# A change to a kernel

A Trainium2 kernel in raw Bass for eight cores. Each change is traced through the code before it is run; then its result is given, and at the end why.

## The inputs

From the reference program:

~~~python
D_MODEL = 1024
BATCH = 1
SEQ = 512
DEPTH = 2
D_MIX = D_MODEL
GLA_HEADS = 4
GLA_DK = 64
GLA_DV = 128
GLA_WIDTH = GLA_HEADS * GLA_DV
GLA_KEY_WIDTH = GLA_HEADS * GLA_DK
GLA_GATE_RANK = 16
GLA_GATE_TEMP = 16.0
GLA_CHUNK = 64
MLA_HEADS = 4
MLA_NOPE = 128
MLA_ROPE = 64
MLA_QK = MLA_NOPE + MLA_ROPE
MLA_DV = 128
MLA_WIDTH = MLA_HEADS * MLA_DV
MLA_Q_RANK = 256
MLA_KV_RANK = 128
ROPE_THETA = 10000.0
Q_BLOCK = 128
EPS = 1e-6
IN_SPLITS = (GLA_KEY_WIDTH, GLA_KEY_WIDTH, GLA_WIDTH, GLA_GATE_RANK, GLA_WIDTH,
             MLA_Q_RANK, MLA_KV_RANK, MLA_ROPE, MLA_WIDTH)
D_IN = sum(IN_SPLITS)
DEPTH_2 = 1
HEAD_DIM = 64
DIL_GROUPS = ((128, 1), (512, 4), (2048, 16))
N_GROUPS = 3
HEADS_PER_GROUP = 4
N_ATTN_HEADS = N_GROUPS * HEADS_PER_GROUP
ATTN_W = N_ATTN_HEADS * HEAD_DIM
ATTN_OUT_W = HEADS_PER_GROUP * HEAD_DIM
BLK = 128
SGU_CHUNK = 128
SGU_GROUPS = 4
SGU_W = 512
SGU_GROUP_W = SGU_W // SGU_GROUPS
N_BRANCH = 2
MEM_LEN = 256
MEM_HEADS = 4
def setup_inputs(seed=0):
    out = dict(first_inputs(seed))
    for name, value in second_inputs(seed + 1).items():
        if name != "x":
            out[name + "_2"] = value
    return out
def setup_inputs(seed=0):
    import zlib
    import numpy as np
    out = dict(_drawn_inputs(seed))
    spreads = {}
    factors = {'b_gla_gate': 8.0,
     'gla_norm_g': 4.099,
     'mla_q_norm_g': 8.0,
     'mla_kv_norm_g': 8.0,
     'q_head_g': 8.0,
     'k_head_g': 8.0,
     'g_mix_2': 6.139,
     'b_gate_2': 3.853,
     'g_sgu_2': 8.0,
     'g_cross_2': 8.0,
     'g_mem_2': 8.0,
     'g_ffn_2': 11.857}
    for name, (base, spread) in spreads.items():
        noise = np.random.default_rng([zlib.crc32(name.encode()), seed]).standard_normal(out[name].shape)
        drawn = base * np.exp(spread * noise) if base else spread * noise
        out[name] = __import__('jax').numpy.asarray(drawn.astype(out[name].dtype))
    for name, factor in factors.items():
        out[name] = (out[name] * factor).astype(out[name].dtype)
    return out
~~~

## The kernel

This version passes the check below. Parts that the changes do not touch are left out, as marked.

~~~python
from contextlib import ExitStack
import numpy as np
import concourse.bass as bass
from concourse import mybir
ALU = mybir.AluOpType
ACT = mybir.ActivationFunctionType
F32 = mybir.dt.float32
F32R = mybir.dt.float32r
I32 = mybir.dt.int32
U32 = mybir.dt.uint32
AX_X = mybir.AxisListType.X
N_CORES = 8
P = 128
S = 512
D = 1024
T = S // P
DK = D // P
# ... lines 18 to 37 left out
DIRECT = ('q2', 'u', 'g', 'bs', 'ba', 'wo2', 'qc', 'oc', 'gu', 'dn')
# ... lines 39 to 42 left out
KEPT = 3 * P
# ... lines 44 to 47 left out
FFN = FF // FFW
FOLDS = 3
HRING = 6
RRING = 3
MORE_SLOTS = 4
LATE_SLOTS = 6
LAST_SLOTS = 8
TEMP_SLOTS = 3
FFN_SLOTS = 4
OLD_SLOTS = 2
EARLY_SLOTS = 4
RING_SLOTS = 12
OWN_RING = 4
UNIT = 1024
# ... lines 62 to 67 stand in the diff
GAINS = [("q_head_g", "q_head_g", 1), ("k_head_g", "k_head_g", 1), ("norm_g", "norm", DK), ("mla_q_norm_g", "mq", 2),
         ("mla_kv_norm_g", "mkv", 1), ("gla_norm_g", "gla", 1), ("b_gla_gate", "bg", 2), ("g_mix_2", "mix", DK),
         ("b_gate_2", "bgate", 16), ("g_sgu_2", "sgu", 4), ("g_cross_2", "cross", DK), ("g_mem_2", "mem", DK),
         ("g_ffn_2", "ffn", DK)]
LAYERED = 7
def alibi_slopes():
    def pow2(n):
        start = 2.0 ** (-8.0 / n)
        return [start ** (i + 1) for i in range(n)]
    s = pow2(8) + pow2(16)[0::2][:4]
    return np.array(sorted(s, reverse=True), np.float32).reshape(3, 4)
SEMAPHORES = [
    "act_exp", "act_sq", "alpha_exp", "alpha_in", "angles", "attn_bias", "c_copied", "c_hi", "c_norm",
# ... lines 81 to 89 left out
    "v_copied", "vm_copied", "vmem_copied", "w_hi", "w_split", "w_split_dve", "w_used", "ws_masked",
    "wst_copied", "x", "x_half", "x_hi", "x_rs", "x_split", "x_squares", "xn", "xn_act", "y_hi", "y_split", "ya", "yc", ] + [f"w_raw{slot}" for slot in range(RRING + MORE_SLOTS + LATE_SLOTS + LAST_SLOTS + TEMP_SLOTS + OLD_SLOTS + FFN_SLOTS + RING_SLOTS - T) if
     slot != RRING + MORE_SLOTS + LATE_SLOTS + LAST_SLOTS + TEMP_SLOTS + OLD_SLOTS + 1]
def weight_units():
    units, blocks = [], {}
    def stream(key, pieces, row0, k_tiles, n, per=2):
        ids = []
        for k0 in range(0, k_tiles, per):
            kk = min(per, k_tiles - k0)
            ids.append((len(units), kk))
            units.append((kk, n, [(name, l, row0 + k0 * P, col, width) for name, l, col, width in pieces]))
        blocks[key] = ids
    for l in range(DEPTH):
# ... lines 103 to 111 left out
        for part_, r in (("wog", 0), ("wom", 512)):
            for b in range(2):
                stream((part_, l, b), [("w_out", l, b * 512, 512)], r, 4, 512)
# ... lines 115 to 133 left out
    for part_ in range(1, 3):
        stream(("vc", part_), values, (part_ + 1) * D // 4, DK // 4, 512)
    for b in range(2):
        stream(("oc", b), [("w_o_cross_2", 0, b * 512, 512)], 0, 4, 512)
    def ffn_in(i):
        stream(("gu", i), [("w_gate_up_2", 0, g * FF + i * FFW, FFW) for g in range(2)], 0, DK, 512)
    def ffn_out(i, halves=range(2)):
        for b in halves:
            stream(("dn", i, b), [("w_down_2", 0, b * 512, 512)], i * FFW, 2, 512)
    ffn_in(0)
    ffn_in(1)
    for i in range(2, FFN):
        ffn_in(i)
        ffn_out(i - 2)
    for b in range(2):
        ffn_out(FFN - 2, [b])
        ffn_out(FFN - 1, [b])
# ... lines 151 to 157 stand in the diff
        self.marks[key] = (sem, self.value[sem])
        return self.marks[key]
class Engine:
    def __init__(self, counts, sems, engine):
        self.counts, self.sems, self.engine = counts, sems, engine
        self.seen, self.last = {}, (None, 0)
    def wait_ge(self, sem, value):
        if value > self.seen.get(id(sem), 0):
            self.engine.wait_ge(sem, value)
            self.seen[id(sem)] = value
    def mark(self, sem, *key, frees=None, by=1):
        name, value = self.counts.add(sem, (sem,) + key, by)
        self.last = (self.sems[name], value)
        if frees is not None:
            self.counts.readers.setdefault(frees, []).append(self.counts.marks[(sem,) + key])
        return by
    def raises(self, key, frees=None):
        return self.sems[key[0]], self.mark(*key, frees=frees)
def program(nc, ctx, known, a, out):
    c = Counts(known)
    sems = {name: ctx.enter_context(nc.semaphore(name)) for name in SEMAPHORES}
    def done(*key):
        if known is None:
            return None, 0
        name, value = known.marks[key]
        return sems[name], value
    def at(*key):
        return done(*key)[1]
    def sb(name, shape, dt=F32):
        return ctx.enter_context(nc.sbuf_tensor(name, shape, dt))
    ident = sb("ident", [P, P])
    fold = sb("fold", [P, OWN])
    with ExitStack() as here:
        w_rings = here.enter_context(nc.sbuf_tensor("w_rings", [P, 2 * HRING, UNIT], F32))
    w_hi = sb("w_hi", [P, HRING, UNIT], F32R)
    w_lo = sb("w_lo", [P, HRING, UNIT], F32R)
    w_raw = sb("w_raw", [P, RRING, UNIT])
# ... lines 195 to 207 left out
    def kb(v):
        return int(v * KB)
    FIRST_AT, X_AT, A_AT = kb(-58), kb(-48), kb(-32)
    def place(name, shape, at, dt=F32):
        with ExitStack() as here:
            if at > FIRST_AT:
                here.enter_context(nc.sbuf_tensor(name + "_pad", [P, (at - FIRST_AT) // 4], F32))
            return here.enter_context(nc.sbuf_tensor(name, shape, dt))
# ... lines 216 to 266 left out
    u_t = place("u_t", [P, 4, OWN], kb(41.5))
    stage = place("stage", [P, AW // 2], kb(42.5))
    folded = place("folded", [P, FOLDS, 256], kb(46.5))
    ident_rs = place("ident_rs", [P, P], kb(50))
    sv = place("sv", [P, SGW], kb(50.5))
    w_st = place("w_st", [P, 4, OWN], kb(52.5))
    sg_b = place("sg_b", [P, 4, OWN], kb(15))
    mixed = place("mixed", [P, 4, OWN], kb(54.5))
    run_hl = place("run_hl", [P, 2, DK, P], kb(0), F32R)
    gate = place("gate", [P, 16, OWN], kb(57.5))
    part = place("part", [P, 8, OWN], kb(61.5))
    mix_own = place("mix_own", [P, DK, OWN], kb(65))
    pct = place("pct", [P, 4, P], kb(65))
    yc = place("yc", [P, CH, OWN], kb(67))
# ... lines 281 to 286 stand in the diff
    sv_sq = place("sv_sq", [P, SGW], kb(13))
    km_t = place("km_t", [P, 4, MEM], 0)
    v_mem = place("v_mem", [P, 2, 512], kb(4))
    qc_t = place("qc_t", [P, 4, OWN], kb(8))
    pc = place("pc", [P, 2, MEM], kb(9))
    ya = place("ya", [P, 2, OWN], kb(11))
    pad_keys = place("pad_keys", [P, 2, KEYS], kb(53))
    dist_work = place("dist_work", [P, 3, KEYS], kb(57))
    mem_sq = place("mem_sq", [P, D], kb(46.5))
    mem = place("mem", [P, 2, D], X_AT + kb(4))
    g_fin = place("g_fin", [P, D], X_AT + kb(4))
    f_silu = place("f_silu", [P, 2, OWN], X_AT + kb(8))
    f_prod = place("f_prod", [P, 3, 2, OWN], X_AT + kb(8.5))
    w_more = place("w_more", [P, MORE_SLOTS, UNIT], kb(73))
    w_temp = place("w_temp", [P, TEMP_SLOTS, UNIT], kb(53))
    w_late = place("w_late", [P, LATE_SLOTS, UNIT], kb(16))
    w_early = place("w_early", [P, EARLY_SLOTS, UNIT], kb(45))
    a_raw = place("a_raw", [P, LAST_SLOTS, UNIT], A_AT)
# ... lines 305 to 312 left out
    def tile_columns(t):
        half_, odd = divmod(t, 2)
        return slice(half_ * 2 * P + odd, (half_ + 1) * 2 * P, 2)
# ... lines 316 to 319 left out
    def half_columns(ap, l, half_):
        if l == 0:
            return ap[:, half_ * 2 * P:(half_ + 1) * 2 * P]
        return ap.rearrange("p (g c) -> p g c", c=4)[:, :, 2 * half_:2 * half_ + 2]
# ... lines 324 to 336 left out
        to, six = dst.rearrange("p (t i q) -> p t i q", t=T, q=2), by_six(src).rearrange("p i j -> p j i")
# ... lines 338 to 347 left out
    def run_columns(part_):
        return part_[:, :, P:KEPT].rearrange("p k (q i) -> p k q i", q=2)[:, :, :, OWN:P].bitcast(F32)
    units, blocks = weight_units()
    n_units = len(units)
    direct = {u for key, ids in blocks.items() if key[0] in DIRECT for u, _ in ids}
    split_units = [u for u in range(n_units) if u not in direct]
    turn_of = {u: i for i, u in enumerate(split_units)}
    first_split = turn_of[blocks[("k2p",)][0][0]]
    def ring_row(u):
        n = turn_of[u]
        return n % HRING if n < first_split else (first_split + (n - first_split) % OWN_RING) % HRING
    def ring_before(u):
        n = turn_of[u]
        if n >= first_split + OWN_RING:
            return split_units[n - OWN_RING]
        return split_units[n - HRING] if n >= HRING else None
    def unit_view(ring, u, kk, n):
        return ring[:, ring_row(u), 0:kk * n].rearrange("p (k n) -> p k n", k=kk)
    slots, slot_sem = [], []
    for ring_, n_ in ((w_raw, RRING), (w_more, MORE_SLOTS), (w_late, LATE_SLOTS), (a_raw, LAST_SLOTS),
                      (w_temp, TEMP_SLOTS), (w_old, OLD_SLOTS)):
        slots += [ring_[:, s, :] for s in range(n_)]
    slots += [ring_[:, :] for ring_ in w_ffn] + [w_first[:, :]]
    slot_sem = list(range(len(slots) - 1))
    slots += [w_early[:, s, :] for s in range(EARLY_SLOTS)]
    MORE, LATE = RRING, RRING + MORE_SLOTS
    LAST = LATE + LATE_SLOTS
    TEMP = LAST + LAST_SLOTS
    OLD = TEMP + TEMP_SLOTS
    IN_FFN = OLD + OLD_SLOTS
    FIRST = IN_FFN + FFN_SLOTS
    EARLY = FIRST + 1
    slot_sem.append(IN_FFN)
    slot_sem += [LAST + s for s in range(EARLY_SLOTS)]
    slot_sem[IN_FFN + 1] = TEMP + 1
    IN_RINGS = EARLY + EARLY_SLOTS
    rows = [(first_split + i) % HRING for i in range(OWN_RING, HRING)]
    rows += [s for s in range(HRING) if s not in rows]
# ... lines 386 to 391 stand in the diff
    scored = ("psum_ready", "s", 1, MH - 1, T - 1)
    joins = {0: [(s, None, n_units) for s in range(RRING)]
             + [(EARLY + s, None, RRING + EARLY_SLOTS - 1) for s in range(EARLY_SLOTS)]}
    for u_, *joining in (
            (first_own - 22, FIRST, ("psum_ready", "hT", ("norm", 1), 1, DK // 2 - 1), last_of("wo2", 1)),
            (first_own - 3, OLD, ("gla_intra", 1, 1, 1), n_units),
            (first_own + 15, IN_FFN + 2, ("psum_ready", "pv", 1, MH - 1), n_units),
            (first_own + 16, OLD + 1, ("exps", 1, MH - 1, T - 1), n_units),
            (first_own - 4, MORE + 1, ("psum_ready", "go", 1, 1, 1), n_units),
            (first_own + 2, LATE + 1, ("psum_ready", "krT", 1, 1), last_of("v2p")),
            (first_own + 3, TEMP, ("psum_ready", "knT", 1, MH - 1), last_of("u")),
            (first_own + 4, MORE + 3, ("q_roped", 1), n_units),
            (first_own + 6, LATE + 3, scored, last_of("q2")),
            (first_own + 7, LATE + 0, scored, n_units),
            (first_own + 8, MORE + 0, scored, n_units),
            (first_own + 9, LATE + 2, scored, last_of("v2p")),
            (first_own + 10, LATE + 4, scored, last_of("v2p")),
            (first_own + 11, TEMP + 1, scored, last_of("g", 1)),
            (first_own + 12, TEMP + 2, scored, last_of("g", 3)),
            (first_own + 13, LATE + 5, ("psum_ready", "pT", 1, MH - 1, T - 1), last_of("g", 1)),
            (first_own + 14, MORE + 2, ("y_split", 1, GH + MH - 1), n_units)):
        joins[u_] = [tuple(joining)]
    joins[blocks[("kc",)][0][0] + 8] = [(LATE + s, ("psum_ready", "dv"), n_units) for s in range(1, LATE_SLOTS)]
    half_ = LAST_SLOTS // 2
    joins[first_own + JOIN_S] = [(LAST + s, ("psum_ready", "v2n", 2), n_units) for s in range(half_)]
    first_ffn = blocks[("gu", 0)][0][0]
    joins[first_ffn + JOIN_C] = [(s, ("psum_ready", "vc", 2, 1), n_units) for s in
                                 [LAST + half_ + s_ for s_ in range(half_)] + [IN_RINGS + s_ for s_ in range(2 * (HRING - OWN_RING), RING_SLOTS)]]
    for u_, *joining in (
            (first_ffn + JOIN_A, TEMP, ("psum_ready", "bs", 1), n_units),
            (first_ffn + JOIN_A + 1, TEMP + 2, ("psum_ready", "wo2", 1), n_units),
            (first_ffn + JOIN_B, IN_FFN, ("psum_ready", "cs"), n_units),
            (first_ffn + JOIN_B + 1, IN_FFN + 3, ("psum_ready", "cpT"), n_units),
            (first_ffn + JOIN_B + 2, IN_FFN + 1, ("psum_ready", "cpv"), n_units)):
        joins[u_] = joins.get(u_, []) + [tuple(joining)]
# ... lines 427 to 438 stand in the diff
        kk, n, _ = units[u]
        return slots[slot_of[u]][:, 0:kk * n]
    by_vector = {u for l in range(DEPTH) for key in (("mg", l), ("wog", l, 0), ("wog", l, 1))
                 for u, _ in blocks[key][2 if key[0] == "mg" else 0:]}
    on_dve = [u >= first_own or u in by_vector for u in range(n_units)]
    added = ([("u",)] + [("g", b) for b in range(4)] + [("bs", b) for b in range(2)]
             + [("ba", b) for b in range(2)] + [("qc",)] + [("gu", i) for i in range(FFN)])
    def folded_of(key):
        return folded[:, added.index(key) % FOLDS, :]
    def feature_tiles(ps, n=2):
        return ps.rearrange("p (f r i) -> p r f i", f=n, r=2)
    def by_two(ap):
        return ap.rearrange("p (r f) i -> p r f i", r=2)
    row, n_rows = {}, 0
    for i, (_, name, n) in enumerate(GAINS):
# ... lines 454 to 463 left out
    norms = [("norm", 0), ("norm", 1), "mix"]
    def bank(key):
        b = (known.bank if known else c.bank).get(key, 0)
# ... lines 467 to 469 left out
    def _(engine):
        pe = Engine(c, sems, engine)
        holder, count, done_units, ring = [None] * 8, [0], [0], list(range(8))
        def take(key):
            b = ring[count[0] % len(ring)]
            count[0] += 1
            if holder[b] is not None:
                for reader in (known.readers[holder[b]] if known else []):
# ... lines 478 to 486 left out
        def transposes(key, pieces, dst_n=P):
            ps = take(key)
            for j, (src, off) in enumerate(pieces):
# ... lines 490 to 492 left out
        def product(key, mode, outs, n, hi, lo, x_key=None, sel=token_tile, cols=slice(0, S), k0=0,
# ... lines 494 to 496 left out
            total = sum(kk for _, kk in blocks[key])
            k = 0
            for u, kk in blocks[key]:
                pe.wait_ge(*done("w_split", u))
                wh, wl = (unit_view(r, u, kk, n) for r in (w_hi, w_lo))
                for j in range(kk):
                    if x_key is not None:
                        pe.wait_ge(*done(*x_key, k0 + k))
                    for m in outs:
# ... lines 506 to 521 left out
                        for i, (lhs, rhs) in enumerate(pairs):
# ... lines 523 to 530 left out
                if k < total:
                    done_units[0] += 1
                    ins.then_inc(sems["w_used"], pe.mark("w_used"))
                c.marks[("w_used", u)] = c.marks[("w_used",) if k < total else ("psum_ready",) + key + (outs[-1],)]
# ... lines 535 to 537 left out
        def product_by_token(keys, tiles, hi, lo, x_key=None, k0=0, last=T - 1):
            for t in tiles:
                for key in keys:
                    ps = take(key + (t,))
                    total = sum(kk for _, kk in blocks[key])
                    k = 0
                    for u, kk in blocks[key]:
                        pe.wait_ge(*done("w_split", u))
                        wh, wl = (unit_view(r, u, kk, 512) for r in (w_hi, w_lo))
                        for j in range(kk):
                            if x_key is not None:
                                pe.wait_ge(*done(*x_key, k0 + k))
# ... lines 550 to 554 left out
                        if t == last:
                            done_units[0] += 1
                            if k < total:
                                ins.then_inc(sems["w_used"], pe.mark("w_used"))
                                c.marks[("w_used", u)] = c.marks[("w_used",)]
                    ins.then_inc(sems["psum_ready"], ready(key + (t,)))
                    if t == last:
                        c.marks[("w_used", u)] = c.marks[("psum_ready",) + key + (t,)]
        def mix_transposes(part_, t):
            per = 2 if part_ == "a" else 4
            for k in range(DK):
                if t == T - 1 and k == 0:
                    pe.wait_ge(sems["xn"], at("xn", "mix", t))
                if k == (0 if t < T - 1 else DK // 2):
                    pe.wait_ge(sems["xn_act"], at("xn_act", "mix", t))
                if len(turned[part_]) <= k // per:
                    turned[part_].append(take(("hT", "mix", part_, k // per)))
                at_ = (k % per) * (KEPT - P if part_ == "a" else P) + (P if t == T - 1 else 0)
                ins = nc.tensor.transpose(turned[part_][k // per][:, at_:at_ + P], xn[:, t, k * P:(k + 1) * P], ident[:, :])
                if t > 1 and k % per == per - 1:
                    ins.then_inc(sems["psum_ready"], ready(("hT", "mix", part_, k // per)))
        turned = {"a": [], "b": []}
        def half_transposes(l, half_):
            nm, banks = ("norm", l), []
            for t in (2 * half_, 2 * half_ + 1):
                for k in range(DK):
# ... lines 581 to 585 left out
                    if len(banks) <= k // 2:
                        banks.append(take(("hT", nm, half_, k // 2)))
                    to = banks[k // 2][:, (k % 2) * 2 * P:(k % 2 + 1) * 2 * P]
                    ins = nc.tensor.transpose(tile_in_half(to, t, l), xn[:, t, k * P:(k + 1) * P], ident[:, :])
                    if t % 2 == 1 and k % 2 == 1:
                        ins.then_inc(sems["psum_ready"], ready(("hT", nm, half_, k // 2)))
        def product_by_halves(key, l, n, hi, lo, sel, turned_behind):
            for half_ in range(2):
                banks, k = {}, 0
                for i, (u, kk) in enumerate(blocks[key]):
                    pe.wait_ge(*done("w_split", u))
                    wh, wl = (unit_view(r, u, kk, n) for r in (w_hi, w_lo))
                    for j in range(kk):
                        pe.wait_ge(*done("x_split", ("norm", l), half_, k))
                        for m in (2 * half_, 2 * half_ + 1):
# ... lines 601 to 612 left out
                    if half_ == 1:
                        if k < DK:
                            done_units[0] += 1
                            ins.then_inc(sems["w_used"], pe.mark("w_used"))
                        c.marks[("w_used", u)] = c.marks[("w_used",) if k < DK else ("psum_ready",) + key + (T - 1,)]
                    if half_ == 0 and i == turned_behind:
# ... lines 619 to 622 left out
        for l in range(DEPTH):
# ... lines 624 to 659 left out
            def gla_update(tp):
                for cc in range(2):
                    ps = take(("gu", l, tp, cc))
                    rows_ = slice(64 * cc, 64 * cc + 64)
                    for tt in range(2):
                        t = 2 * tp + tt
                        if 2 * t + cc == NCH - 1:
                            continue
# ... lines 668 to 673 left out
            def gla_out(tp):
# ... lines 675 to 688 left out
                def from_states():
                    for tt in range(2):
                        for cc in range(2):
                            ch = 4 * tp + 2 * tt + cc
                            if ch == 0:
                                continue
# ... lines 695 to 759 left out
            def mla_turn(h):
                for i in range(t0, T):
                    pe.wait_ge(*done("probs", l, h, i))
# ... lines 763 to 765 left out
            def mla_out(h):
# ... lines 767 to 771 left out
                for j in range(T):
                    pe.wait_ge(*done("probs_t", l, h, j))
# ... lines 774 to 795 left out
        def own_product(key, lhs, wait, n=512, ps=None, first=True, final=True):
            if ps is None:
                ps = take(key)
            total = sum(kk for _, kk in blocks[key])
            k = 0
            for u, kk in blocks[key]:
                pe.wait_ge(*done("w_raw", u))
                raw = raw_view(u).rearrange("p (k n) -> p k n", k=kk)
                for j in range(kk):
                    pe.wait_ge(*done(*wait(k)))
# ... lines 806 to 811 left out
                if k < total:
                    ins.then_inc(sems["w_used"], pe.mark("w_used"))
# ... lines 814 to 816 left out
        def turn(key, by=ident):
            ps = take(("T",) + key)
            pe.wait_ge(*done("folded", key))
# ... lines 820 to 830 left out
        def own_transposes(nm, b):
            ps = take(("hT", nm, b))
            pe.wait_ge(sems["own_x"], at("own_x", nm, b))
            for k in range(DK // 2):
                at_ = (b * DK // 2 + k) * P
                ins = nc.tensor.transpose(ps[:, k * OWN:(k + 1) * OWN], x[OWN_ROWS, T - 1, at_:at_ + P],
                                          ident[OWN_ROWS, OWN_ROWS])
            ins.then_inc(sems["psum_ready"], ready(("hT", nm, b)))
# ... lines 839 to 869 left out
        for b in range(4):
# ... lines 871 to 873 left out
            if b == 1:
# ... lines 875 to 880 left out
                ins.then_inc(sems["psum_ready"], ready(("mix",)))
# ... lines 882 to 895 left out
        for g in range(3):
            pe.wait_ge(*done("pt2", g))
# ... lines 898 to 979 left out
    def _(engine):
        act = Engine(c, sems, engine)
        rounded, look_ahead = [0], [LOOK]
        def round_until(n):
            while rounded[0] < min(n, n_units):
# ... lines 985 to 988 left out
                kk, n_, _ = units[u]
                act.wait_ge(*done("w_raw", u))
                if ring_before(u) is not None:
                    act.wait_ge(*done("w_used", ring_before(u)))
# ... lines 993 to 1005 left out
        def square_half(nm, t):
            act.wait_ge(*done("x_half", nm))
            nc.scalar.activation(xn[:, t, 0:D // 2], x[:, t, 0:D // 2], ACT.Square,
                accum_out=st[:, HALF:HALF + 1]).then_inc(sems["half_squares"], act.mark("half_squares", nm))
        def square_tile(nm, t, begin=0):
            act.wait_ge(*done("x", nm, t))
            nc.scalar.activation(xn[:, t, begin:D], x[:, t, begin:D], ACT.Square,
                accum_out=st[:, SS + t:SS + t + 1]).then_inc(sems["x_squares"], act.mark("x_squares", nm, t))
        def norm_squares(nm, tiles):
            round_until(first_units[1] + 1)
            for t in tiles:
                if t == T - 1:
                    square_half(nm, t)
                if t == tiles[0]:
                    act.wait_ge(*done("xn_free", nm))
                square_tile(nm, t, D // 2 if t == T - 1 else 0)
                scale_tile(nm, t)
        def round_mix(part_):
            per, cols = (2, slice(0, KEYS)) if part_ == "a" else (4, slice(KEYS, KEPT))
            n_tok = cols.stop - cols.start
            for k in range(DK):
                ps = bank_of("hT", "mix", part_, k // per, look=-1)
                nc.scalar.activation(a_hi[:, k, cols], ps[:, k % per * n_tok:(k % per + 1) * n_tok], ACT.Copy,
                    scale=gain("mix", k)).then_inc(sems["x_hi"], act.mark("x_hi", "mix", part_, k))
        def round_half(l, half_, ks, look=-1):
            nm = ("norm", l)
            for k in ks:
# ... lines 1033 to 1035 left out
                nc.scalar.activation(half_columns(a_hi[:, k, :], l, half_), half_of_bank(ps, k, l), ACT.Copy,
                    scale=gain(nm, k)).then_inc(sems["x_hi"], act.mark("x_hi", nm, half_, k))
        for l in range(DEPTH):
# ... lines 1039 to 1149 left out
            for b in range(2):
                for t in range(t0, T):
                    ps = bank_of("uq", l, b, t)
                    for hh in range(2):
                        col = QS + 8 * b + 2 * t + hh
                        if (l, b, t) > (0, 0, 1):
                            act.wait_ge(sems["act_sq"], c.value["act_sq"] - 3)
# ... lines 1157 to 1245 left out
        act.wait_ge(*done("xn_free", "mix"))
        square_tile("mix", 1)
        scale_tile("mix", 1)
        square_half("mix", 3)
        square_tile("mix", 3, D // 2)
        scale_tile("mix", 3)
        round_until(mix_units[3] + 1)
        round_mix("a")
        square_tile("mix", 2)
        scale_tile("mix", 2)
# ... lines 1256 to 1351 left out
        def copy_halves(i, look):
            ps = bank_of("gu", i, look=look)
            act.wait_ge(sems["psum_ready"], at("psum_ready", "T", *added[added.index(("gu", i)) - FOLDS]))
# ... lines 1355 to 1358 left out
        for i in range(FFN):
            look = 2 if i >= FFN - 2 else HRING - 1
# ... lines 1361 to 1369 left out
        for b in range(2):
            half_ = slice(b * D // 2, (b + 1) * D // 2)
# ... lines 1372 to 1379 left out
    def _(engine):
# ... lines 1381 to 1384 left out
        def split_low(u):
            kk, n_, _ = units[u]
            dve.wait_ge(sems["w_hi"], at("w_hi", u))
            if ring_before(u) is not None:
                dve.wait_ge(*done("w_used", ring_before(u)))
# ... lines 1390 to 1397 left out
        def lo_past(key, look=None):
# ... lines 1399 to 1404 left out
        def rsqrt(n, scale, sig, first=0, ss=SS, to=RS, rest=-0.5 * EPS, part_=slice(0, P)):
# ... lines 1406 to 1408 left out
            v.tensor_scalar(w, st[part_, ss + first:ss + first + n], -0.5 * scale, rest, ALU.mult,
                ALU.add).then_inc(sems["dve_step"], dve.mark("dve_step"))
# ... lines 1411 to 1414 left out
            v.tensor_scalar(rs.bitcast(I32), rs.bitcast(I32), -1.0, float(0x5f3759df + 2 ** 30 - 2 ** 22), ALU.mult,
                ALU.add).then_inc(sems["dve_step"], dve.mark("dve_step"))
# ... lines 1417 to 1438 left out
        def norm_tile(nm, t):
            rest = -0.5 * EPS
            if t == T - 1 and nm != norms[0]:
                rest = st[:, HALF + 1:HALF + 2]
                dve.wait_ge(sems["half_squares"], at("half_squares", nm))
                v.tensor_scalar(rest, st[:, HALF:HALF + 1], -0.5 / D, -0.5 * EPS, ALU.mult,
                    ALU.add).then_inc(sems["dve_step"], dve.mark("dve_step"))
# ... lines 1446 to 1457 left out
        def split_half(l, half_, ks, look=None):
            nm = ("norm", l)
            for k in ks:
                ps = bank_of("hT", nm, half_, k // 2, look=-1)
                dve.wait_ge(sems["x_hi"], at("x_hi", nm, half_, k | 1))
# ... lines 1463 to 1465 left out
        def split_mix(part_):
            per, cols = (2, slice(0, KEYS)) if part_ == "a" else (4, slice(KEYS, KEPT))
            n_tok = cols.stop - cols.start
            for k in range(DK):
                ps = bank_of("hT", "mix", part_, k // per, look=-1)
                dve.wait_ge(sems["x_hi"], at("x_hi", "mix", part_, k - k % per + per - 1))
# ... lines 1472 to 1474 left out
        def residual(key, b, tiles):
            for t in tiles:
                ps = bank_of(*key, b, t, look=2)
                v.tensor_tensor(x[:, t, b * 512:(b + 1) * 512], x[:, t, b * 512:(b + 1) * 512], ps,
                    ALU.add).then_inc(sems["dve_step"], dve.mark("dve_step", frees=key + (b, t)))
        def residual_tile(key, halves, nm, t, first=0):
            if t == first:
                dve.wait_ge(*dve.last)
            for b in halves:
                ps = bank_of(*key, b, t, look=2)
                name = ("x", nm, t) if b == 1 else ("x_half", nm) if t == T - 1 else STEP
                v.tensor_tensor(x[:, t, b * 512:(b + 1) * 512], x[:, t, b * 512:(b + 1) * 512], ps,
                    ALU.add).then_inc(*dve.raises(name, frees=key + (b, t)))
# ... lines 1488 to 1516 left out
        def angles():
# ... lines 1518 to 1539 left out
            for w, shift in ((0, 0.0), (1, 0.25)):
                sc = sincos[:, w].rearrange("p t d -> p (t d)")
                dve.wait_ge(*dve.last)
                v.tensor_scalar(turns, ang, 1.0 / two_pi, shift, ALU.mult, ALU.add).then_inc(sems["dve_step"],
                    dve.mark("dve_step"))
                dve.wait_ge(*dve.last)
                v.tensor_scalar(turns, turns, magic, None, ALU.add).then_inc(sems["dve_step"], dve.mark("dve_step"))
# ... lines 1547 to 1551 left out
                for piece in parts:
                    dve.wait_ge(*dve.last)
                    v.scalar_tensor_tensor(out=sc, in0=turns, scalar=-piece, in1=sc, op0=ALU.mult,
                        op1=ALU.add).then_inc(sems["dve_step"], dve.mark("dve_step"))
                dve.wait_ge(*dve.last)
                v.tensor_scalar(sc, sc, shift * two_pi, None, ALU.add).then_inc(sems["dve_step"],
# ... lines 1558 to 1563 left out
        for l in range(DEPTH):
# ... lines 1565 to 1598 left out
            dve.wait_ge(sems["psum_ready"], at("psum_ready", "hT", nm, 1, DK // 2 - 1))
# ... lines 1600 to 1603 left out
            v.tensor_reduce(st[:, SS:SS + 4], csq[:, :, 0:256], AX_X, ALU.add).then_inc(sems["dve_step"],
                dve.mark("dve_step"))
            dve.wait_ge(*dve.last)
            v.tensor_reduce(st[:, SS + 4:SS + 8], csq[:, :, 256:384], AX_X, ALU.add).then_inc(sems["dve_step"],
                dve.mark("dve_step"))
            dve.wait_ge(*dve.last)
            v.tensor_reduce(st[:, KPS:KPS + 4], csq[:, :, 384:C_W], AX_X, ALU.add).then_inc(sems["dve_step"],
# ... lines 1611 to 1626 left out
            def rotate(out_ap, src, nh, sig, angle0=0, tiles=T, halves=()):
# ... lines 1628 to 1644 left out
                v.tensor_tensor(out_ap[:, :, :, half:ROPE], ra, rb, ALU.add).then_inc(*dve.raises(sig))
# ... lines 1646 to 1653 left out
            for m in range(2):
                ps = bank_of("logit", l, m)
                dve.wait_ge(*dve.last)
                v.tensor_scalar(z_t[:, m, :], ps, gain(("bg", l), m), None, ALU.add).then_inc(sems["dve_step"],
# ... lines 1658 to 1661 left out
            for m in range(2):
# ... lines 1663 to 1669 left out
                v.tensor_tensor_scan(b_t[:, m, :], scan_keep[:, :], z_t[:, m, :], 0.0, ALU.mult,
                    ALU.add).then_inc(sems["cumulated"], dve.mark("cumulated", l))
# ... lines 1672 to 1704 left out
            for ch in range(NCH - 1):
                tp, tt, cc = ch // 4, (ch // 2) % 2, ch % 2
                ps = bank_of("gu", l, tp, cc)
                for m in range(2):
# ... lines 1709 to 1715 left out
                    else:
                        dve.wait_ge(*dve.last)
                        v.scalar_tensor_tensor(out=states[:, ch + 1, m, :], in0=states[:, ch, m, :],
                            scalar=e_b[:, m, ch * GCH + GCH - 1:ch * GCH + GCH], in1=upd, op0=ALU.mult,
                            op1=ALU.add).then_inc(sems["gla_state"], dve.mark("gla_state", l, ch + 1, frees=fr))
            intra_keep(1)
            for i in range(4):
# ... lines 1723 to 1726 left out
                v.tensor_reduce(st[:, GLA_SS:GLA_SS + 16].rearrange('p (t m q) -> p t m q', t=T, m=2)[:,
                    2 * tp:2 * tp + 2, :, par], buf.rearrange('p (t m d) -> p t m d', t=2, m=2), AX_X,
                    ALU.add).then_inc(sems["og_squares"], dve.mark("og_squares", l, i))
# ... lines 1730 to 1737 left out
            v.tensor_reduce(st[:, SS:SS + 16], k_sq[:, :, :, :].rearrange("p b h d -> p (b h) d"), AX_X,
                ALU.add).then_inc(sems["dve_step"], dve.mark("dve_step"))
            ssk = st[:, SS:SS + 16].rearrange("p (b t h) -> p b t h", b=2, t=T)
            dve.wait_ge(*dve.last)
            v.tensor_tensor(ssk, ssk, st[:, KPS:KPS + 4].unsqueeze(1).unsqueeze(3).to_broadcast([P, 2, T, 2]),
                ALU.add).then_inc(sems["dve_step"], dve.mark("dve_step"))
# ... lines 1744 to 1754 left out
            lo_until(blocks[("mg", l)][-1][0] + 1)
# ... lines 1756 to 1760 left out
            lo_until(blocks[("wog", l, 1)][1][0])
# ... lines 1762 to 1783 left out
            lo_until(blocks[("wog", l, 1)][1][0] + 1)
            residual(("wog", l), 0, range(t0, T))
            def maxima(h):
                for i in range(t0, T):
                    ps = bank_of("s", l, h, i, look=2 if h == 0 else None)
# ... lines 1789 to 1792 left out
                    v.tensor_tensor_reduce(out=ps[:, 0:n], in0=ps[:, 0:n], in1=unseen(l, i),
                        scale=-QK ** (-0.5), scalar=-NEG, op0=ALU.add, op1=ALU.min,
# ... lines 1795 to 1811 left out
            for h in range(MH):
                if h + 1 < MH:
                    maxima(h + 1)
                for j in (1, 3):
# ... lines 1816 to 1820 left out
                    c.marks[("probs_t", l, h, j)] = c.marks[("probs_tv", l, h, j)]
# ... lines 1822 to 1841 left out
            lo_until(blocks[("wom", l, 1)][-1][0] + 3)
            nxt = ("norm", l + 1) if l + 1 < DEPTH else "mix"
            c.marks[("xn_free", nxt)] = c.marks[("mla_y", l, MH - 1)]
        def own_rsqrt(nm):
            dve.wait_ge(sems["own_squares"], at("own_squares", nm))
            rsqrt(1, 1.0 / D, ("own_rs", nm), ss=OWN_SS, to=OWN_RS, part_=OWN_ROWS)
        def own_residual(key, b, nm):
            ps = bank_of(*key, b)
            dve.wait_ge(*dve.last)
            for r in range(2):
                quarter = x[OWN_ROWS, T - 1, b * 512 + r * 256:b * 512 + (r + 1) * 256]
                v.tensor_tensor(quarter, quarter, ps[HALVES[r], 0:256], ALU.add).then_inc(sems["own_x"],
                    dve.mark("own_x", nm, b, frees=key + (b,)))
        def own_split(nm, b):
            ps = bank_of("hT", nm, b)
            own = slice(b * DK // 2, (b + 1) * DK // 2)
            dve.wait_ge(*dve.last)
            v.tensor_tensor(own_g[:, own, :], own_tiles(ps, DK // 2), gains_of(nm, DK // 2, b * DK // 2),
                ALU.mult).then_inc(sems["own_gained"], dve.mark("own_gained", nm, b, frees=("hT", nm, b)))
# ... lines 1861 to 1876 left out
        def copy_halves(key, look=None):
            ps = bank_of(*key, look=look)
            before = added.index(key) - FOLDS
# ... lines 1880 to 1882 left out
        for t in OUT_ORDER[1][:-1]:
            residual_tile(("wom", DEPTH - 1), (0, 1), "mix", t, first=1)
            norm_tile("mix", t)
        lo_until(blocks[("k2p",)][1][0] + 1)
        residual_tile(("wom", DEPTH - 1), (0,), "mix", 2)
        lo_until(blocks[("k2p",)][3][0] + 1)
        residual_tile(("wom", DEPTH - 1), (1,), "mix", 2)
        split_mix("a")
        norm_tile("mix", 2)
        dve.wait_ge(*dve.last)
        own_columns = slice(2 * P - OWN, 2 * P)
        v.tensor_tensor(mix_own[:, :, :], a_hi[:, :, own_columns].bitcast(F32), a_lo[:, :, own_columns].bitcast(F32),
            ALU.add).then_inc(sems["mix_split"], dve.mark("mix_split"))
# ... lines 1896 to 1904 left out
        for t in range(2):
            lo_past(("q2",))
            dve.wait_ge(*dve.last)
            v.tensor_tensor_reduce(out=mem_sq[:, :], in0=mem[:, t, :], in1=mem[:, t, :], scale=1.0,
                scalar=0.0, op0=ALU.mult, op1=ALU.add, accum_out=st[:,
# ... lines 1910 to 1915 left out
        for g in (1, 2, 0):
            ps = bank_of("ds", g)
            for pr in range(2):
                tile = 2 * g + pr
                dve.wait_ge(*dve.last)
                v.scalar_tensor_tensor(out=p2[:, tile, :], in0=dist[:, g, :], scalar=st[:, SLOPE + tile:SLOPE + tile + 1],
                    in1=ps[:, pr * KEYS:(pr + 1) * KEYS], op0=ALU.mult, op1=ALU.add).then_inc(sems["attn_bias"],
# ... lines 1923 to 1927 left out
        lo_past(("v2n", 2), HRING)
# ... lines 1929 to 1932 left out
        step(v.tensor_tensor, lse, lse, mx, ALU.add)
# ... lines 1934 to 1939 left out
        step(v.tensor_tensor, all_, al[:, 0:2], al[:, 2:4], ALU.add)
        step(v.tensor_tensor, all_, all_, al[:, 4:6], ALU.add)
# ... lines 1942 to 1946 left out
        for g in range(3):
            two = p2[:, 2 * g:2 * g + 2, :]
            dve.wait_ge(*dve.last)
            v.tensor_tensor(two, two, weight[:, 2 * g:2 * g + 2].unsqueeze(2).to_broadcast([P, 2, KEYS]),
                ALU.mult).then_inc(sems["p2_scaled"], dve.mark("p2_scaled", g))
        lo_past(("sv", 0), HRING)
        dve.wait_ge(sems["sv_gelu"], at("sv_gelu"))
        dve.wait_ge(*dve.last)
        v.tensor_tensor_reduce(out=sv_sq[:, :], in0=sv[:, :], in1=sv[:, :], scale=1.0, scalar=0.0, op0=ALU.mult,
            op1=ALU.add, accum_out=st[:, SV_SS:SV_SS + 1]).then_inc(sems["dve_step"], dve.mark("dve_step"))
# ... lines 1957 to 1960 left out
        def gate_bias(b):
            ps = bank_of("T", "g", b)
            v.tensor_tensor(by_two(gate[:, 4 * b:4 * b + 4, :]), feature_tiles(ps[:, 0:256]),
                by_two(gains_of("bgate", 4, 4 * b)), ALU.add).then_inc(sems["gate_in"], dve.mark("gate_in", b, frees=("T", "g", b)))
# ... lines 1965 to 1967 left out
        ps = bank_of("mix")
        dve.wait_ge(*dve.last)
        v.tensor_tensor(mixed[:, :, :], own_tiles(ps), gains_of("sgu", 4), ALU.mult).then_inc(sems["dve_step"],
            dve.mark("dve_step", frees=("mix",)))
        step(v.tensor_tensor, mixed[:, :, :], mixed[:, :, :], sg_b[:, :, :], ALU.add)
# ... lines 1973 to 1981 left out
        c.marks[("pt2", 2)] = c.marks[("attn_bias", "pt2")]
# ... lines 1983 to 2001 left out
        for b in range(2):
# ... lines 2003 to 2009 left out
            v.tensor_tensor(whole, whole, second, ALU.add).then_inc(sems["merged"], dve.mark("merged", b))
# ... lines 2011 to 2026 left out
        for i in range(FFN):
            look = (2 if i == FFN - 2 else 1) if i >= FFN - 2 else LOOK_DVE_OWN
            ps = bank_of("T", "gu", i, look=look)
# ... lines 2030 to 2034 left out
            lo_past(("T", "gu", i), look + 1)
        lo_until(n_units)
        dve.wait_ge(sems["load_mem"], at("load_g_fin"))
        for b in range(2):
            own_residual(("dn", FFN - 1), b, "fin")
            half_ = slice(b * D // 2, (b + 1) * D // 2)
            step(v.tensor_tensor, xn[OWN_ROWS, T - 1, half_], x[OWN_ROWS, T - 1, half_], g_fin[OWN_ROWS, half_], ALU.mult)
        rest = st[OWN_ROWS, OWN_REST:OWN_REST + 1]
        dve.wait_ge(sems["own_squares"], at("own_squares", "fin", 0))
        step(v.tensor_scalar, rest, st[OWN_ROWS, OWN_SS:OWN_SS + 1], -0.5 / D, -0.5 * EPS, ALU.mult, ALU.add)
        dve.wait_ge(sems["own_squares"], at("own_squares", "fin", 1))
        rsqrt(1, 1.0 / D, ("own_rs", "fin"), ss=OWN_SS + 1, to=OWN_RS, rest=rest, part_=OWN_ROWS)
# ... lines 2047 to 2050 left out
    def _(engine):
# ... lines 2052 to 2063 left out
        def lo_until(n):
            while split[0] < min(n, n_units):
                u = split[0]
                split[0] += 1
                if on_dve[u]:
                    continue
                kk, n_, _ = units[u]
                pool.wait_ge(sems["w_hi"], at("w_hi", u))
                if ring_before(u) is not None:
                    pool.wait_ge(*done("w_used", ring_before(u)))
                g.tensor_tensor(w_lo[:, ring_row(u), 0:kk * n_], raw_view(u), w_hi[:, ring_row(u),
                    0:kk * n_].bitcast(F32), ALU.subtract).then_inc(sems["w_split"], pool.mark("w_split", u))
# ... lines 2076 to 2101 left out
        for group, cols, first in ((0, slice(0, P), -P), (0, slice(P, 2 * P), -P - 1),
                                   (1, slice(0, P), -3 * P), (1, slice(P, 2 * P), -P),
                                   (2, slice(0, P), -3 * P), (2, slice(P, 2 * P), -P)):
            part_ = dist[:, group, cols]
            pool.wait_ge(*pool.last)
            g.iota(part_.bitcast(I32), [[2, cols.stop - cols.start]], base=first, channel_multiplier=-2).then_inc(
                sems["pool_step"], pool.mark("pool_step"))
            pool.wait_ge(*pool.last)
            g.tensor_copy(part_, part_.bitcast(I32)).then_inc(sems["pool_step"], pool.mark("pool_step"))
        pool.wait_ge(*pool.last)
        g.iota(classes[:, :].bitcast(I32), [[-1, P]], base=P, channel_multiplier=1).then_inc(sems["const"],
            pool.mark("const", "block2"))
        lo_until(n_units)
    @block.sync
    def _(engine):
        sp = Engine(c, sems, engine)
        load = nc.sync.dma_start
        def put(sem, dst, src, key=None, **kw):
            load(dst, src, **kw).then_inc(sems[sem], sp.mark(sem, by=16))
            c.marks[key or (sem,)] = c.marks[(sem,)]
        loaded = [0]
        def load_units(n):
            while loaded[0] < min(n, n_units):
                u = loaded[0]
# ... lines 2126 to 2131 stand in the diff
            return ap.partition_broadcast(n)
        xa = a["x"].rearrange("(t p) d -> p t d", p=P)
        for t in range(T):
            put(f"load_x{t}", x[:, t, :], xa[:, t, :], key=("x", norms[0], t))
            if t == 0:
                put("load_gains", g_rows[0:NROW, :], a["gains"])
            else:
                load_units(t)
        load_units(RRING + 1)
        put("load_place_sg_b", st[:, TRG + AT:TRG + 2 * AT].bitcast(I32), a["positions"], key=("place_read",))
        load_units(RRING + EARLY_SLOTS)
        put("load_small", gate_up[:, :, :], a["w_gla_gate_up"].rearrange("l r n -> r l n"))
        for l in range(DEPTH):
            put("load_small", headg[:, l, 0, :], spread(a["q_head_g"][l, NOPE:QK], P))
            put("load_small", headg[:, l, 1, :], spread(a["k_head_g"][l, NOPE:QK], P))
        for i in range(T):
            put("load_small", masks[:, mask_at[i]:mask_at[i + 1]], spread(a["pad"][0:(i + 1) * P], P))
        put("load_small", masks[:, mask_at[T]:mask_at[T] + 2 * P], spread(a["pad"][0:2 * P], P))
        put("load_small", ws[:, :, :], a["w_sgu_own"].rearrange("g t s -> t g s"))
        load_units(2 * RRING + EARLY_SLOTS)
        sp.wait_ge(*done("w_split", RRING + EARLY_SLOTS - 1))
        put("load_place_sg_b", pad_keys[:, :, :].rearrange("p w k -> p (w k)"), spread(a["pad"][S:S + 2 * KEYS], P), key=("pad_read",))
        def load_past(*key, look=LOOK):
# ... lines 2155 to 2161 stand in the diff
        put("load_mem", g_fin[:, :], spread(a["g_final_2"], P), key=("load_g_fin",))
        load_units(n_units)
        for b, ready in enumerate(("result_act", "result")):
            half_ = slice(b * D // 2, (b + 1) * D // 2)
            sp.wait_ge(sems[ready], at(ready))
            put("stored", out[:, half_], xn[OWN_ROWS, T - 1, half_])
        sp.wait_ge(sems["stored"], 2 * 16)
    return c
NAMES = ["w_gla_gate_up", "q_head_g", "k_head_g", "mem_2", "g_final_2"]
def packed_weights(inputs):
    units, _ = weight_units()
    out = np.zeros((len(units), P, UNIT), np.float32)
    for u, (kk, n, pieces) in enumerate(units):
        at = 0
        for name, l, row, col, width in pieces:
            block = np.asarray(inputs[name])[l, row:row + kk * P, col:col + width].reshape(kk, P, width)
# ... lines 2178 to 2181 left out
def core_inputs(core, x_all, positions, w_sgu, b_sgu):
# ... lines 2183 to 2193 left out
    rows = w_sgu[:, own, :]
    odd_keys = rows[:, :, odd::2]
    if odd:
        even_keys = rows[:, :, 0::2]
    else:
        even_keys = np.concatenate([np.zeros((4, OWN, 1), np.float32), rows[:, :, 1:P - 1:2]], axis=2)
    return {"x": tiles, "positions": angle_places.reshape(AT, P).T, "pad": pad_orders,
            "w_sgu_own": np.concatenate([odd_keys, even_keys], axis=2), "b_sgu_own": b_sgu[:, own]}
def kernel(**inputs):
    import concourse.bacc as bacc
    from concourse.bass_utils import run_bass_kernel_spmd
    gains = [np.asarray(inputs[name]).reshape(-1, np.asarray(inputs[name]).shape[-1])[:, 0:n * P].reshape(-1, P)
             for name, _, n in GAINS]
    shared = {name: np.ascontiguousarray(inputs[name]) for name in NAMES}
    shared["gains"] = np.concatenate(gains)
    shared["weights"] = packed_weights(inputs)
    in_maps = []
    for core in range(N_CORES):
        own = core_inputs(core, np.asarray(inputs["x"])[0], np.asarray(inputs["positions"])[0],
                          np.asarray(inputs["w_sgu_spatial_2"])[0], np.asarray(inputs["b_sgu_spatial_2"])[0])
        arrays = {**shared, **{name: np.ascontiguousarray(arr) for name, arr in own.items()}}
        in_maps.append({"in_" + name: arr for name, arr in arrays.items()})
    counts = None
    for _ in range(2):
        nc = bacc.Bacc("TRN2", target_bir_lowering=False, num_devices=1,
                       dynamic_dma_scratch_size=1024)
        aps = {name[3:]: nc.dram_tensor(name, arr.shape, mybir.dt.from_np(arr.dtype), kind="ExternalInput").ap()
               for name, arr in in_maps[0].items()}
# ... lines 2222 to 2227 stand in the diff
        run, odd = divmod(core, 2)
        result[0, run * P + odd:(run + 1) * P:2] = r.results[core]["out_0"]
    return result
~~~

## The check

Each version is built for the chip and then run in the instruction-level simulator with its race detector on. The run must end, and the outputs must be finite and agree with the reference within bounds. A version can fail by a data race, a semaphore race, a deadlock, NaN or inf, wrong values, a read of memory that it has not written, or a refusal by the build. The simulator fills memory that was never written with NaN and refuses most reads of bytes that still belong to an earlier tile.

## Change 1, to the kernel above

~~~diff
--- before.py
+++ after.py
@@ -62,6 +62,7 @@
 JOIN_A, JOIN_B, JOIN_C = 10, 20, 16
 JOIN_R = 22
 JOIN_S = 39
+PAIRS_FROM, PAIR_WITHIN = ("g", 2), 6
 LOOK = 4
 LOOK_DVE = 3
 LOOK_DVE_OWN = 4
@@ -151,7 +152,7 @@
     return units, blocks
 class Counts:
     def __init__(self, known):
-        self.known, self.value = known, {}
+        self.known, self.value, self.paired = known, {}, set()
         self.marks, self.readers, self.bank, self.units = {}, {}, {}, {}
     def add(self, sem, key, by=1):
         self.value[sem] = self.value.get(sem, 0) + by
@@ -281,6 +282,7 @@
     m_hl = place("m_hl", [P, 2, DK, MEM], A_AT + kb(16), F32R)
     own_sq = place("own_sq", [P, D], kb(57))
     w_ffn = [place(f"w_ffn{s}", [P, UNIT], kb(at_)) for s, at_ in enumerate((0, 4, 69, 9))]
+    w_ffn_two = place("w_ffn_two", [P, 2, UNIT], 0)
     w_old = place("w_old", [P, OLD_SLOTS, UNIT], FIRST_AT)
     w_first = place("w_first", [P, UNIT], X_AT)
     own_g = place("own_g", [P, DK, OWN], X_AT + kb(2))
@@ -386,6 +388,16 @@
     slots += [w_rings[:, s + half_, :] for part_ in (rows[0:HRING - OWN_RING], rows[HRING - OWN_RING:]) for half_ in (0, HRING)
               for s in part_]
     slot_sem += list(range(FIRST, FIRST + RING_SLOTS))
+    ring_slot = {row_: IN_RINGS + i for i, row_ in enumerate(
+        s + half_ for part_ in (rows[0:HRING - OWN_RING], rows[HRING - OWN_RING:]) for half_ in (0, HRING) for s in part_)}
+    two_slots = {}
+    for ring_, first_, firsts in ((w_raw, 0, [0]), (w_more, MORE, [0, 2]), (w_late, LATE, [0, 2, 4]),
+                                  (a_raw, LAST, [0, 2, 4, 6]), (w_temp, TEMP, [1]), (w_old, OLD, [0])):
+        for s in firsts:
+            two_slots[first_ + s, first_ + s + 1] = ring_[:, s:s + 2, :]
+    two_slots[IN_FFN, IN_FFN + 1] = w_ffn_two[:, :, :]
+    for s in range(0, 2 * HRING, 2):
+        two_slots[ring_slot[s], ring_slot[s + 1]] = w_rings[:, s:s + 2, :]
     first_own = blocks[("k2p",)][0][0]
     def last_of(*key):
         return blocks[key][-1][0]
@@ -427,12 +439,27 @@
     u_ = first_own + JOIN_R
     joins[u_] = joins.get(u_, []) + [(IN_RINGS + s_, ("psum_ready", "wom", 1, 1, OUT_ORDER[1][-1]), n_units) for s_ in range(2 * (HRING - OWN_RING))]
     slot_of, freed_by, free = [], [], []
-    for u in range(n_units):
+    paired = c.paired
+    while len(slot_of) < n_units:
+        u = len(slot_of)
         free = [entry for entry in joins.get(u, []) + free if entry[2] >= u]
-        slot, event, last_unit = free.pop(0)
-        slot_of.append(slot)
-        freed_by.append(event)
-        free.append((slot, ("w_used" if u in direct else "w_split", u), last_unit))
+        takes = free[0:1]
+        if blocks[PAIRS_FROM][0][0] <= u < n_units - 1:
+            free = [entry for entry in joins.get(u + 1, []) + free if entry[2] >= u]
+            near = {entry[0]: entry for entry in free[0:PAIR_WITHIN] if entry[2] > u}
+            two = [(free.index(near[b]), free.index(near[a_]), a_, b) for a_, b in two_slots if a_ in near and b in near]
+            takes = free[0:1]
+            if two:
+                _, _, a_, b = min(two, key=lambda entry: max(entry[0:2]))
+                takes = [near[a_], near[b]]
+                paired.add(u)
+            elif u + 1 in joins:
+                joins[u + 1] = []
+        for i, entry in enumerate(takes):
+            free.remove(entry)
+            slot_of.append(entry[0])
+            freed_by.append(entry[1])
+            free.append((entry[0], ("w_used" if u + i in direct else "w_split", u + i), entry[2]))
     def slot_semaphore(n):
         return f"w_raw{n}" if n < FIRST + RING_SLOTS - T else f"load_x{n - (FIRST + RING_SLOTS - T)}"
     def raw_view(u):
@@ -2126,6 +2153,14 @@
                 kk, n_, _ = units[u]
                 if freed_by[u] is not None:
                     sp.wait_ge(*done(*freed_by[u]))
+                if u in paired:
+                    sp.wait_ge(*done(*freed_by[u + 1]))
+                    rows_of_two = a["weights"][u:u + 2].rearrange("t p n -> (t p n)").rearrange("(p m) -> p m", p=P)
+                    put(slot_semaphore(slot_sem[slot_of[u]]), two_slots[slot_of[u], slot_of[u + 1]].rearrange(
+                        "p s n -> p (s n)"), rows_of_two, key=("w_raw", u))
+                    c.marks[("w_raw", u + 1)] = c.marks[("w_raw", u)]
+                    loaded[0] += 2
+                    continue
                 put(slot_semaphore(slot_sem[slot_of[u]]), raw_view(u), a["weights"][u, :, 0:kk * n_], key=("w_raw", u))
                 loaded[0] += 1
         def spread(ap, n):
@@ -2155,7 +2190,7 @@
             if known is not None:
                 load_units(known.units[key] + look)
             sp.wait_ge(sems["psum_ready"], at("psum_ready", *key))
-        load_past("hT", "mix", "b", 1, look=24)
+        load_past("hT", "mix", "b", 1, look=23)
         put("load_place_sg_b", sg_b[:, :, :].rearrange("p g t -> p (g t)"), spread(a["b_sgu_own"].rearrange("g t -> (g t)"), P))
         put("load_mem", mem[:, :, :], a["mem_2"][0].rearrange("(t p) d -> p t d", p=P), key=("load_memory",))
         load_past("hT", "ffn", 1, look=EARLY - HRING)
@@ -2222,6 +2257,8 @@
         out = nc.dram_tensor("out_0", (OWN, D), F32, kind="ExternalOutput").ap()
         with ExitStack() as ctx:
             counts = program(nc, ctx, counts, aps, out)
+    for u in counts.paired:
+        shared["weights"][u:u + 2] = shared["weights"][u:u + 2].transpose(1, 0, 2).reshape(2, P, UNIT)
     r = run_bass_kernel_spmd(nc, in_maps, core_ids=list(range(N_CORES)))
     result = np.empty((1, S, D), np.float32)
     for core in range(N_CORES):
~~~

### Trace

1. Hunks in order.
   - Constants: `PAIRS_FROM = ("g", 2)`, `PAIR_WITHIN = 6`.
   - `Counts` gains the set `paired`.
   - `w_ffn_two` [P, 2, UNIT] is placed at 0, over `w_ffn` slots 0 and 1.
   - `ring_slot` and `two_slots` map slot pairs to two-unit views.
   - The allocation loop can give units u and u+1 two adjacent slots, and takes joins of u+1 early.
   - `load_units` issues one DMA for a pair, on the first slot's semaphore.
   - `look=24` becomes 23 before the `sg_b` and `mem` loads.
   - The host interleaves the rows of paired units in `shared["weights"]`.

2. Does the DMA fetch the right bytes? The source is units u and u+1 flattened, 2*128*1024 elements, then "(p m) -> p m", so m = 2048. Row p is flat [2048p, 2048p+2048). The host writes `transpose(1, 0, 2).reshape(2, P, UNIT)`: flat order p, t, n. Row p therefore holds unit u's row p and then unit u+1's row p. The destination "p s n -> p (s n)" puts the first 1024 in the first slot and the rest in the second. Values match. Both sides have 128 outer rows and a contiguous 8 KiB run, and the dtype is unchanged. That is legal for a DMA from SP.

3. Does the host edit reach the inputs? `in_maps` is built earlier, from `{**shared, ...}`. Only the per-core arrays go through `ascontiguousarray` there; `shared["weights"]` is the same object in every map. The slice assignment is in place. Its right side reshapes a transposed non-contiguous view, so it is a copy made before the write. The edit runs once, after both build passes. Pairs are disjoint because the loop advances by two. The interleaved data is seen.

4. Adjacency of the slots. `w_raw` (0,1); `w_more` (0,1),(2,3); `w_late` three pairs; `a_raw` four; `w_old` one: each view is `ring_[:, s:s + 2, :]`, matching `slots += [ring_[:, s, :]...]`. `w_ffn` stands at 0 and 4 KiB, and a unit is 4096 bytes, so `w_ffn_two` at 0 covers exactly [0, 8 KiB). For the rings, `ring_slot` enumerates the same nested order as `slots += [w_rings[:, s + half_, :] ...]`, so physical row r maps to its own slot; pairs (0,1) to (10,11) are physically adjacent. A unit of less than 1024 columns also gets its zero tail written, but inside its own slot. `raw_view` still reads `slots[slot_of[u]][:, 0:kk * n]`. The placed view itself adds no high-water space: 0 to 8 KiB lies below `w_more` at 73.

5. The allocation loop. For u before `("g", 2)`, only `takes = free[0:1]` runs, as before. From there, say u and u+1 with 20 free entries: joins of u+1 go to the front; `near` holds those of the first six with `entry[2] > u`, so the slot lives to u+1. The minimum picks the earliest pair; `takes = [near[a_], near[b]]` keeps physical order, a_ for u and b for u+1. Each gets its own `freed_by` and a new entry naming `u + i`. Does a join enter twice? In the pair case the next trip reads u+2. In the single case `joins[u + 1] = []`. No duplicate. At u = n_units-1 the guard `u < n_units - 1` leaves a single. If u+1 expires an entry, the filter of the next trip drops it.

6. `w_temp` pair (TEMP+1, TEMP+2): TEMP+1 ends at `last_of("g", 1)` and no later join names it, so it should not pair from g,2 on. That matters because `slot_sem[IN_FFN + 1] = TEMP + 1`; only the single load of IN_FFN+1 raises it then. The IN_FFN pair raises semaphore IN_FFN, shared with FIRST, whose last unit is in `wo2`; the IN_FFN join waits for `psum_ready cs`. Placement of `cs` after `wo2` on PE is not printed but the join existed already with the same semaphore.

7. Is the memory free when the pair's DMA starts? `sp.wait_ge(*done(*freed_by[u]))` and, for a pair, `sp.wait_ge(*done(*freed_by[u + 1]))` both precede `put`. For FFN slots these are `cs` (`km_t` read) and `cpv` (`v_mem` read). Rings wait for `wom` or `vc`, 2, 1. Both halves are covered. In the first pass `done` gives (None, 0), and 0 is not above `seen`'s default 0, so no instruction.

8. Does the consumer of unit u+1 wait? `c.marks[("w_raw", u + 1)] = c.marks[("w_raw", u)]`: same semaphore, same full +16. PE in `own_product` and ACT in `round_until` both use `done("w_raw", u)`. DVE and Pool read raw after `w_hi`, which ACT raises after that wait.

9. Can increments mix on one semaphore? Pairs are disjoint as slot sets, so no other pair raises slot a_'s semaphore. Before its next DMA, SP waits until unit u was consumed, whose consumer saw the full value. Both units direct: PE waits once. Both split: ACT waits once. A mixed pair (u split, u+1 direct) is different: DVE may free slot a_ and the semaphore may get a next increment before PE has waited for the old value. The value can then only be at or above the one needed, with the data already landed, so memory stays correct. Whether such a pair exists depends on hidden stream lines 115 to 133; whether a detector would object to that excess is not stated. Open but small.

10. Deadlock by later slots? Every entry in `free` names a unit below u or a join event. Waiting for up to the sixth entry means waiting for older units to be used; PE takes streams in the load order as far as printed (`gu`, `dn` in the order of `ffn_in`, `ffn_out`). A join of u+1 taken at u moves its event wait by one unit only: for example `vc`, 2, 1 at first_ffn+15 instead of +16, an event needing only units before first_ffn. No printed cycle.

11. `load_units(n)` may overshoot by one. Before `sg_b` and `mem`, the bound is units+23, so an overshoot reaches at most the old units+24. That closes the suspicion that SP could wait for an event behind `mem`. At `load_past("hT", "ffn", 1, ...)` the bound can rise by one; what follows is `g_fin`, read only after `lo_until(n_units)` on DVE, so no earlier event depends on it.

12. `Counts` in pass two rebuilds `paired` by the same deterministic loop, and `counts.paired` of that pass drives the host edit. They agree.

13. Weighing: data layout, views, waits and marks close. The riskiest access is the two-slot DMA, closed by the added wait on `freed_by[u + 1]`. Residual risks are the shared semaphore in a mixed pair and a hidden order that differs from the load order. A pass is forecast.

Verdict before the run: it passes the check (chance of passing: 77 in 100).

### Result

The version read memory that it had not written, or went out of bounds.

~~~text
RuntimeError: Attempt to read data for sbuf tensor w_ffn0 (id: 153) accessed memory that's potentially conflicting with
  - w_ffn_two (line 216, 
~~~

## Trying a fix

The message, cut after "line 216, ", says that a read of `w_ffn0` (id 153) met bytes held by `w_ffn_two`, a tensor made in `place`. The added `w_ffn_two` lies at 0 with 8 KiB, over `w_ffn` slots 0 and 1 at 0 and 4 KiB. A pair in (IN_FFN, IN_FFN + 1) is loaded through `two_slots`, so the DMA writes `w_ffn_two`; `raw_view` then reads `slots[IN_FFN]`, still `w_ffn0`. Equal addresses do not make the two tensors one owner. The added `w_ffn_two` entry of `two_slots` set this off. Single loads and readers must name the tensor that the pair writes, so the repair belongs in `slots`. The other printed pairs (`w_raw`, `w_more`, `w_late`, `a_raw`, `w_temp`, `w_old`, `w_rings`) already use one tensor for both views.

~~~diff
--- before.py
+++ after.py
@@ -370,5 +370,5 @@
                       (w_temp, TEMP_SLOTS), (w_old, OLD_SLOTS)):
         slots += [ring_[:, s, :] for s in range(n_)]
-    slots += [ring_[:, :] for ring_ in w_ffn] + [w_first[:, :]]
+    slots += [w_ffn_two[:, s, :] for s in range(2)] + [ring_[:, :] for ring_ in w_ffn[2:]] + [w_first[:, :]]
     slot_sem = list(range(len(slots) - 1))
     slots += [w_early[:, s, :] for s in range(EARLY_SLOTS)]
~~~

Slots IN_FFN and IN_FFN + 1 are now read, and singly loaded, through `w_ffn_two`, at the same addresses. Slot numbers, semaphores and space stay as they are. One half may be claimed while `km_t` or `v_mem` still holds the other; `w_late` already joins slot by slot in the same way, so ownership should go by bytes. A race or a deadlock in the new pairing, hidden by this stop, remains possible, but the waits printed cover both slots. Chance of passing: 80 in 100.

The patched version passed the check.

The pass confirms that the fault was the split ownership of slots IN_FFN and IN_FFN + 1, and the patch removes it: write and read now name one tensor. Addresses, DMAs and waits are as before, and no overlap or pairing is given up. The program thus does the same work on the same bytes as change 1; the patch alters only the tensor names by which the simulator keeps ownership. The definition of `w_ffn` could be mended too, since it still places two tensors that `slots` no longer uses. The run did not test a chip.

## Why change 1 failed

The rule that decides the case stands in the check's own text: most reads of bytes that still belong to an earlier tile are refused. The message shows how it applies here: bytes written through `w_ffn_two` belong to that tensor, and a read through `w_ffn0` is refused although the addresses are equal. In the passing kernel each of these slots was both written and read through `raw_view`, so one tensor owned its bytes.

A chip would likely not be harmed (not run). The consumer waits on the pair's full completion mark, and the Trainium skill page "DMA: Bandwidth & Descriptors" says that the full 16 means the data has landed.

The trace in hindsight. Step 4 went wrong. It computed that "`w_ffn_two` at 0 covers exactly [0, 8 KiB)" and closed on equal addresses. It did not ask under which tensor the bytes are written and under which they are read. Two printed lines showed it: `two_slots[IN_FFN, IN_FFN + 1] = w_ffn_two[:, :, :]` for the write, and `slots += [ring_[:, :] for ring_ in w_ffn]` for the read.

Step 13 repeats the miss: it lists the views as closed and takes the two-slot DMA to be closed by the added wait. What step 7 says of the waits holds, but waits on both `freed_by` events order the accesses and do not change which tensor owns the bytes.

The mixed-pair doubt of step 9 touches lines that stand unchanged in the patched version, whose run reported no race. Such an excess is also harmless by rule: SP issues the slot's next DMA after unit u is consumed, so the new increment is ordered after the ones that PE's wait counts.

To carry over. When a change adds a second tensor over existing slots for a wider DMA, compare the name that the DMA writes with the name that the consumer reads; in this simulator, for most reads, equal addresses do not make a write under one tensor readable under another.
